# A change to a kernel

A Trainium2 kernel in Tile. Each change is traced through the code before it is run; then its result is given, and at the end why.

## The inputs

From the reference program:

~~~python
D_MODEL = 1024
BATCH = 1
SEQ = 256
DEPTH = 1
D_MIX = D_MODEL
HG_HEADS = 4
HG_DK = 128
HG_DV = 128
HG_WIDTH = HG_HEADS * HG_DV
HG_CHUNK = 64
SA_HEADS = 4
SA_HEAD_DIM = 64
SA_WIDTH = SA_HEADS * SA_HEAD_DIM
IDX_HEADS = 8
IDX_DIM = 32
IDX_TOPK_MAX = 256
IDX_TOPK_DIV = 4
Q_BLOCK = 128
CV_WIDTH = D_MIX - HG_WIDTH - SA_WIDTH
CV_WIDTH_FILTER = 31
D_FF = 4 * D_MODEL
N_MOD = 6
EPS = 1e-6
NEG_BIG = -1e30
TINY = 1e-30
IN_SIZES = (
    HG_HEADS * HG_DK,
    HG_HEADS * HG_DK,
    HG_WIDTH,
    HG_WIDTH,
    SA_WIDTH,
    SA_WIDTH,
    SA_WIDTH,
    IDX_HEADS * IDX_DIM,
    IDX_DIM,
    IDX_HEADS,
    2 * CV_WIDTH,
)
D_IN = sum(IN_SIZES)
DEPTH_2 = 2
CHUNK = 64
P_DIM = 256
MLA_HEADS = 8
MLA_NOPE = 64
MLA_ROPE = 32
MLA_V = 64
Q_LORA = 256
KV_LORA = 256
ROPE_BASE = 10000.0
SB_HEADS = 8
SB_DIM = 64
FOX_HEADS = 16
FOX_DIM = 64
D_FF_2 = ((-(-8 * D_MODEL // 3)) + 255) // 256 * 256
DEEPNORM_ALPHA = (2.0 * DEPTH_2) ** 0.25
N_EVEN = (DEPTH_2 + 1) // 2
def setup_inputs(seed=0):
    out = dict(first_inputs(seed))
    for name, value in second_inputs(seed + 1).items():
        if name != "x":
            out[name + "_2"] = value
    return out
def setup_inputs(seed=0):
    import zlib
    import numpy as np
    out = dict(_drawn_inputs(seed))
    spreads = {}
    factors = {'norm_mix_w': 5.028,
     'norm_mlp_w': 2.863,
     'hg_onorm_w': 8.0,
     'cv_b': 8.0,
     'cv_ln_w': 8.0,
     'cv_ln_b': 25.983,
     'a_q_norm_2': 8.0,
     'a_kv_norm_2': 8.0,
     'ple_b_gate_2': 8.0}
    for name, (base, spread) in spreads.items():
        noise = np.random.default_rng([zlib.crc32(name.encode()), seed]).standard_normal(out[name].shape)
        drawn = base * np.exp(spread * noise) if base else spread * noise
        out[name] = __import__('jax').numpy.asarray(drawn.astype(out[name].dtype))
    for name, factor in factors.items():
        out[name] = (out[name] * factor).astype(out[name].dtype)
    return out
~~~

## The kernel

This version passes the check below. Parts that the changes do not touch are left out, as marked.

~~~python
import math
from contextlib import ExitStack, contextmanager, nullcontext
from itertools import zip_longest
import numpy as np
import concourse.bass as bass
import concourse.tile as tile
from concourse import mybir
from concourse.masks import make_identity
F32 = mybir.dt.float32
F32R = mybir.dt.float32r
U8 = mybir.dt.uint8
AF = mybir.ActivationFunctionType
ALU = mybir.AluOpType
AX = mybir.AxisListType
PSUM = bass.MemoryType.PSUM
P = 128
T = 256
D = 1024
KT = 8
NEG = -1e30
TINY = 1e-30
ALPHA = 4.0 ** 0.25
N_MASK = 7
# ... lines 24 to 36 left out
class Net:
    def __init__(self, ctx, tc, a, out):
        self.ctx, self.tc, self.nc, self.a, self.out = ctx, tc, tc.nc, a, out
        self.const = ctx.enter_context(tc.tile_pool(name="const", bufs=1))
        self.wp = ctx.enter_context(tc.tile_pool(name="wp", bufs=1))
        self.xp = ctx.enter_context(tc.tile_pool(name="xp", bufs=1))
        self.sm = ctx.enter_context(tc.tile_pool(name="sm", bufs=4))
# ... lines 44 to 51 left out
    def nm(self, s):
        self.uid += 1
        return f"{s}_{self.uid}"
    def ps(self, ring="ps"):
        ring = self.rings.get(ring, ring)
        return self.pp.tile([P, 512], F32, tag=ring, name=self.nm(ring), bufs=self.ring_bufs)
    def psum(self, bufs, rings={}):
        self.rings = rings
        return self.tc.tile_pool(name=self.nm("psum"), bufs=bufs, space=PSUM, reuse_waits="tile")
    def side_ps(self):
        return self.ps(self.side_ring)
    def small(self, shape, tag, bufs=4, dt=F32):
        return self.sm.tile(shape, dt, tag=tag, name=self.nm(tag), bufs=bufs)
    SPLITS, RAWS, PARTS, RAWS0, EXTRA = 5, 7, 7, 8, 3
    def mat(self, name, lead):
        m = self.a[name][lead]
        return m[0] if len(m.shape) == 3 else m
    def piece(self, name, lead, r0, r1, c0, c1, split=True):
        self.plan.append((name, lead, r0, r1, c0, c1, split))
    def _load(self, i):
        name, lead, r0, r1, c0, c1, _ = self.plan[i]
        nk, n = (r1 - r0) // P, c1 - c0
        if i < self.start_pieces and name == "ada_w":
            r = self.phase.tile([P, 1024], F32, tag="raw0", name=self.nm("raw0"), bufs=self.RAWS0)[:, :nk * n]
        else:
            r = self.wp.tile([P, 1024], F32, tag="raw", name=self.nm("raw"), bufs=self.RAWS)[:, :nk * n]
        self.nc.sync.dma_start(out=r.rearrange("p (k c) -> p k c", k=nk),
                               in_=self.mat(name, lead)[r0:r1, c0:c1].rearrange("(k p) c -> p k c", p=P))
        self.raws[i] = r
    def _split(self, i):
# ... lines 82 to 93 left out
        pool, sfx, bufs = self.wp, "", self.PARTS
# ... lines 95 to 98 left out
        hi = pool.tile([P, 1024], F32R, tag="whi" + sfx, name=self.nm("whi"), bufs=bufs)[:, :nk * n]
        lo = pool.tile([P, 1024], F32R, tag="wlo" + sfx, name=self.nm("wlo"), bufs=bufs)[:, :nk * n]
        self.split(hi, lo, r)
        self.ready[i] = cols(hi), cols(lo)
    def weight(self, *key):
        i = self.used
        assert self.plan[i][:6] == key, (self.plan[i], key)
        self.used += 1
        self.prefetch(i + 1 + self.ahead)
        return self.ready.pop(i)
    def prefetch(self, n):
        while True:
            if self.splitted < min(self.loaded, n):
                self._split(self.splitted)
                self.splitted += 1
            elif self.loaded < min(len(self.plan), max(self.splitted + self.RAWS, min(self.splitted + self.RAWS + self.RAWS0, self.start_pieces))):
                self._load(self.loaded)
                self.loaded += 1
            else:
                break
    def up_keys(self, name, lead, c0, n=256):
        if n <= P:
            return [(name, lead, 0, D, c0, c0 + n)]
        return [(name, lead, r, r + 512, c0, c0 + n) for r in (0, 512)]
    def down_keys(self, name, lead, r0, n=256, c=D):
        return [(name, lead, r, r + P, 0, c) for r in range(r0, r0 + n, P)]
    def plan_all(self, keys, split=True):
        for k in keys:
            self.piece(*k, split)
    def fetch(self, keys):
        parts = [self.weight(*k) for k in keys]
        return sum((p[0] for p in parts), []), sum((p[1] for p in parts), [])
    def up_w(self, *a, **k):
        return self.fetch(self.up_keys(*a, **k))
    def down_w(self, *a, **k):
        return self.fetch(self.down_keys(*a, **k))
    def split(self, hi, lo, src):
        self.nc.scalar.copy(hi, src)
        self.nc.vector.tensor_tensor(lo, src, hi.bitcast(F32), op=ALU.subtract)
    @staticmethod
    def blocks(x, ks=range(KT)):
        return [x[0][:, k, :] for k in ks], [x[1][:, k, :] for k in ks]
    def ws(self, out, w, cols, x):
        wh, wl = w
        xh, xl = x
        mm = self.nc.tensor.matmul
        n = len(wh)
        for k in range(n):
            mm(out, wh[k][:, cols], xh[k], start=k == 0, stop=False)
            mm(out, wh[k][:, cols], xl[k], start=False, stop=False)
        for k in range(n):
            mm(out, wl[k][:, cols], xh[k], start=False, stop=k == n - 1)
    def as_(self, outs, x, ti, w, colss, st=True, sp=True):
        wh, wl = w
        xh, xl = x
        t = self.tsl(ti)
        mm = self.nc.tensor.matmul
        n = len(wh)
        for k in range(n):
            for s, xx in enumerate((xh, xl)):
                for o, c in zip(outs, colss):
                    mm(o, xx[k][:, t], wh[k][:, c], start=st and k == 0 and s == 0, stop=False)
        for k in range(n):
            for o, c in zip(outs, colss):
                last = mm(o, xh[k][:, t], wl[k][:, c], start=False, stop=sp and k == n - 1)
        return last.ins
    def rstd(self, out, var, eps, scale=1.0):
        nc = self.nc
        t = self.small([P, 1], "rs_t")
        nc.vector.tensor_scalar(t, var, scale, eps, op0=ALU.mult, op1=ALU.add)
        return nc.gpsimd.tensor_tensor(out, t, self.half, op=ALU.pow).ins
    def transpose_half(self, src, h, ring):
        p = self.ps(ring)
        for j in range(4):
            k = 4 * h + j
            self.nc.tensor.transpose(p[:, j * P:(j + 1) * P], src[:, k * P:(k + 1) * P], self.ident)
        return p.rearrange("p (k t) -> p k t", k=4)
    def tsl(self, ti):
        return slice(ti * P, (ti + 1) * P)
    def new_x(self):
        xh = self.xp.tile([P, KT, T], F32R, tag="xh", name=self.nm("xh"), bufs=2)
        xl = self.xp.tile([P, KT, T], F32R, tag="xl", name=self.nm("xl"), bufs=2)
        return xh, xl
    def square_sum(self, y):
        ss = self.small([P, 1], "n_ss")
        junk = self.big("xn", [P, D], bufs=2)
        self.nc.scalar.activation(out=junk, in_=y, func=AF.Square, accum_out=ss)
        return ss
    HALVES = (slice(0, 512), slice(512, D))
    def to_feature(self, src, ti, x, h, ring="ac"):
        ts, ks = self.tsl(ti), slice(4 * h, 4 * h + 4)
        p = self.transpose_half(src, h, ring)
        self.split(x[0][:, ks, ts], x[1][:, ks, ts], p)
# ... lines 192 to 244 left out
    def final_norm_tile(self, ti, x, g):
        rs = self.gated_residual(ti, 1)
        y = self.xtok[ti]
        for h in range(2):
            s = self.HALVES[h]
            self.nc.vector.scalar_tensor_tensor(y[:, s], y[:, s], rs, g[:, s], op0=ALU.mult, op1=ALU.mult)
            self.to_feature(y, ti, x, h)
    def load_vectors(self):
        nc, a = self.nc, self.a
        c = self.const
        self.ident = c.tile([P, P], F32, name="ident")
        make_identity(nc, self.ident)
        self.half = c.tile([P, 1], F32, name="half")
        nc.vector.memset(self.half, -0.5)
        self.ones = c.tile([P, P], F32, name="ones")
        nc.vector.memset(self.ones, 1.0)
        self.eps6 = c.tile([P, 1], F32, name="eps6")
        nc.vector.memset(self.eps6, 1e-6)
        self.sel = c.tile([P, P], F32, name="sel")
# ... lines 264 to 267 left out
    def group(self, items, name, queue):
        nc = self.nc
        rows = self.phase.tile([P, P], F32, tag="vrows", name=self.nm("vrows"), bufs=2)
# ... lines 271 to 278 left out
        def finish():
            p = self.ps()
            nc.tensor.transpose(p[:, :r], rows[:r, :], self.ident[:r, :r])
            t = self.const.tile([P, r], F32, name=name)
            nc.vector.tensor_copy(t, p[:, :r])
            for key, n in items:
                self.v[key] = t[:, pos[key]:pos[key] + n]
        return finish
    def more_vectors(self):
# ... lines 288 to 290 left out
        cw = self.phase.tile([P, 256], F32, name="cvrows")
# ... lines 292 to 295 left out
        self.rope = c.tile([P, 2, 2, 16], F32, name="rope")
        nc.gpsimd.dma_start(out=self.rope.rearrange("p a b c -> p (a b c)"), in_=a["rope"])
        m32 = self.phase.tile([P, N_MASK * 64], mybir.dt.int32, name="m32")
        nc.gpsimd.dma_start(out=m32, in_=a["masks"])
        self.bf = c.tile([16, 1], F32, name="bf")
# ... lines 301 to 309 left out
        w4 = self.phase.tile([P, 64, 1], F32, name="cvw4")
        nc.vector.tensor_copy(w4.rearrange("p a b -> p (a b)"), p[:, :64])
        eye = self.phase.tile([P, 1, 32], F32, name="eye")
# ... lines 313 to 315 left out
        self.cvs = self.xp.tile([P, 64, 32], F32, tag="rows", name="cvs", bufs=1)
        nc.gpsimd.tensor_tensor(self.cvs, eye.to_broadcast([P, 64, 32]), w4.to_broadcast([P, 64, 32]), op=ALU.mult)
        self.mask = c.tile([P, N_MASK, 64], U8, name="masks")
        with self.tc.issue_after(self.last_f):
            nc.vector.tensor_copy(self.mask.rearrange("p a b -> p (a b)"), m32)
        self.mlamask = c.tile([P, 3 * P], F32, name="mlamask")
        nc.gpsimd.memset(self.mlamask, 0.0)
        self.carry = c.tile([P, 3 * P], F32, name="carry")
# ... lines 324 to 331 left out
        self.rep = c.tile([32, P], F32, name="rep")
# ... lines 333 to 336 left out
    def advance(self, n=1):
        for _ in range(n):
            while len(self.active) < self.depth and self.sides:
                self.active.append(self.sides.pop(0))
            if not self.active:
                return
            g = self.active.pop(0)
            try:
                next(g)
                self.active.append(g)
            except StopIteration:
                pass
    @staticmethod
    def together(*gens):
        for _ in zip_longest(*gens):
            pass
    def drain(self, left=0):
        while len(self.active) + len(self.sides) > left:
            self.advance()
            if not left:
                self.prefetch(min(self.splitted + 1, self.used + self.PARTS))
    def weave(self, main, steps, depth=2):
        self.depth = depth
        for _ in main:
            self.advance(steps)
    def up_units(self, w, x, p):
        for i in range(2):
            self.ws(p[:, i, :], w, slice(i * P, (i + 1) * P), x)
            if i == 0:
                yield
    def tok_units(self, w, x, p, n=256):
        for ti in range(2):
            self.as_([p[:, ti, :]], x, ti, w, [slice(0, n)])
            if ti == 0:
                yield
    def bank(self, n=256, ring="ps"):
        return self.ps(ring)[:, :2 * n].rearrange("p (c t) -> p c t", c=2)
    def big(self, tag, shape, dt=F32, bufs=1):
        return self.phase.tile(shape, dt, tag=tag, name=self.nm(tag), bufs=bufs)
    def ada(self):
        nc, c = self.nc, self.const
        cs = self.small([P, 8], "cs", bufs=1)
        nc.scalar.activation(out=cs, in_=self.v["c"], func=AF.Sigmoid)
        ca = self.small([P, 8], "ca", bufs=1)
        nc.vector.tensor_mul(ca, cs, self.v["c"])
        self.cb = c.tile([P, 8, 32], F32, name="cb")
        nc.vector.tensor_copy(self.cb, ca.unsqueeze(2).to_broadcast([P, 8, 32]))
        self.modc = c.tile([P, 4, 8], F32, name="modc")
    def plan_ada(self, m, q):
        self.plan_all(self.up_keys("ada_w", 0, m * D + q * 256), False)
# ... lines 387 to 409 left out
    def gate_bias(self, m):
        self.nc.scalar.dma_start(out=self.grow[:, m // 3, :],
                                 in_=self.a["ada_b"][0][m * D:(m + 1) * D].partition_broadcast(P))
    def load_tokens(self):
        self.xtok = []
        for ti in range(2):
            t = self.xp.tile([P, D], F32, tag="xtok", name=self.nm("xtok"), bufs=2)
            self.nc.scalar.dma_start(out=t, in_=self.a["x"][0][self.tsl(ti), :])
            self.xtok.append(t)
    def first_norm(self):
        nc = self.nc
        self.xt1 = self.big("xt", [P, KT, T])
        for ti in range(2):
            y = self.xtok[ti]
            rs = self.small([P, 1], "n_rs")
            self.norm_pow = self.rstd(rs, self.square_sum(y), 1e-6, 1.0 / D)
            xn = self.big("xn", [P, D], bufs=2)
            nc.vector.tensor_scalar(xn, y, rs, None, op0=ALU.mult)
            for h in range(2):
                nc.scalar.copy(self.xt1[:, 4 * h:4 * h + 4, self.tsl(ti)], self.transpose_half(xn, h, "ac"))
    def modulate(self, x, q):
        nc = self.nc
        xh, xl = x
        for k in (2 * q, 2 * q + 1):
            f = self.big("xf", [P, T], bufs=3)
            self.last_f = nc.vector.tensor_scalar(f, self.xt1[:, k, :], self.modc[:, 1, k:k + 1],
                                                  self.modc[:, 0, k:k + 1], op0=ALU.mult, op1=ALU.add).ins
            self.split(xh[:, k, :], xl[:, k, :], f)
    WARM = 1
    FIRST = [(2816, 296), (512, 512), (0, 512)]
    def plan_start(self):
        for m in (1, 0):
            self.plan_ada(m, 0)
        for q in range(4):
            for i, (c0, n) in enumerate(self.FIRST):
                if i < 2 and q < 3:
                    self.plan_ada(1 - i, q + 1)
                self.piece("w_in", 0, 256 * q, 256 * q + 256, c0, c0 + n)
        self.start_pieces = len(self.plan)
    def start(self):
# ... lines 450 to 452 left out
        banks = [[self.pp.tile([P, 512], F32, tag=f"first{i}_{j}", name=f"first{i}_{j}", bufs=1)
# ... lines 454 to 491 left out
    HP = 32 + T
# ... lines 493 to 495 left out
    ADAS = [(m, q) for m in (3, 4, 2, 5) for q in range(4)]
    def plan_mix1(self):
        ada = list(self.ADAS)
        for (kind, g, c0), n in zip(self.MIX1, self.ADA1):
            self.plan_all(self.up_keys("w_in", 0, c0))
            for _ in range(n):
                self.plan_ada(*ada.pop(0))
        assert not ada
    def lower_bound(self):
# ... lines 505 to 513 left out
        self.lb = self.const.tile([P, 4], F32, name="lb")
        nc.vector.tensor_tensor(self.lb, lbe, lbe, op=ALU.subtract)
        self.lb1 = self.const.tile([P, 4], F32, name="lb1m")
# ... lines 517 to 553 left out
    def index_keys(self):
        nc, t = self.nc, self.t1
        p = self.ps("ac")
        nc.tensor.matmul(p[:, :T], self.rep, t.ikw[:32, :], start=True, stop=True)
        for ti in range(2):
            nc.tensor.transpose(p[:, T + ti * 40:T + ti * 40 + 40], t.ikw[:, self.tsl(ti)], self.ident[:40, :40])
        nc.scalar.copy(t.ik, p[:, :T])
        nc.vector.tensor_scalar(t.iw, p[:, T:T + 80].rearrange("p (a b) -> p a b", a=2)[:, :, 32:40], 8.0 ** -0.5,
                                None, op0=ALU.mult)
# ... lines 563 to 594 left out
    def wait_for(self, *keys):
        while not all(k in self.got for k in keys):
            yield
    def convolve(self):
# ... lines 599 to 617 left out
        self.grow = self.xp.tile([P, 2, D], F32, tag="rows", name="grow", bufs=1)
# ... lines 619 to 622 left out
        nc, big = self.nc, self.big
        mh, ml, acc = self.t1.mh, self.t1.ml, self.cacc
        p = self.side_ps()
        for ch in range(2):
            nc.tensor.matmul(p[:, :T], self.ones, acc[:, ch, :], start=ch == 0, stop=ch == 1)
        for ch in range(2):
            nc.vector.scalar_tensor_tensor(acc[:, ch, :], p[:, :T], -1.0 / 256, acc[:, ch, :], op0=ALU.mult, op1=ALU.add)
        sq = big("sg", [P, 2, T], bufs=2)
        nc.scalar.activation(out=sq, in_=acc, func=AF.Square)
        yield
        for ch in range(2):
            nc.tensor.matmul(p[:, T:2 * T], self.ones, sq[:, ch, :], start=ch == 0, stop=ch == 1)
        rs = big("lg", [P, 3 * P], bufs=2)[:, :T]
        nc.scalar.activation(out=rs, in_=p[:, T:2 * T], func=AF.Ln, scale=1.0 / 256, bias=self.eps6)
        nc.scalar.activation(out=rs, in_=rs, func=AF.Exp, scale=-0.5)
        for ch in range(2):
            nc.vector.tensor_mul(acc[:, ch, :], acc[:, ch, :], rs)
            nc.vector.tensor_scalar(acc[:, ch, :], acc[:, ch, :], self.v["cv_ln_w"][:, ch:ch + 1], self.v["cv_ln_b"][:, ch:ch + 1],
                                    op0=ALU.mult, op1=ALU.add)
        yield
        nc.scalar.activation(out=sq, in_=acc, func=AF.Sigmoid)
        nc.vector.tensor_mul(acc, acc, sq)
        self.split(mh[:, 6:8, :], ml[:, 6:8, :], acc)
    def hgrn(self, g):
        nc, big, t = self.nc, self.big, self.t1
        f, kk, q, qp, vt, hg, mh, ml = t.hf, t.hk, t.hq, t.hqp, t.vt, t.hg, t.mh, t.ml
        hs = slice(2 * g, 2 * g + 2)
        at = big(f"hat{g}", [P, 4, 64])
        nc.gpsimd.memset(at, 0.0)
        def level(lv, kt, qt):
            p = self.side_ps()
            for h in range(2):
                for c in range(4):
                    ts = slice(64 * c, 64 * c + 64)
                    o = 64 * (c % 2)
                    r = 64 * (2 * h + c // 2)
                    nc.tensor.matmul(p[o:o + 64, r:r + 64], kt[:, 2 * g + h, ts], qt[:, 2 * g + h, ts],
                                     start=True, stop=True)
            nc.vector.copy_predicated(at, self.mask[:, lv:lv + 1, :].to_broadcast([P, 4, 64]),
                                      p[:, :256].rearrange("p (g i) -> p g i", g=4))
        level(0, kk, q)
        yield
        tot = f[:, hs, :].rearrange("p h t -> p (h t)")
        qv = qp[:, hs, :].rearrange("p h t -> p (h t)")
        kv = kk[:, hs, :].rearrange("p h t -> p (h t)")
        for lv in range(6):
            b = 1 << lv
            level(1 + lv, kk, qp)
            yield
            n = 512 // (2 * b)
            tv = tot.rearrange("p (n two) -> p n two", two=2)
            q4 = qv.rearrange("p (n two b) -> p n two b", two=2, b=b)
            k4 = kv.rearrange("p (n two b) -> p n two b", two=2, b=b)
            nc.vector.tensor_tensor(q4[:, :, 1, :], q4[:, :, 1, :], tv[:, :, 0:1].to_broadcast([P, n, b]), op=ALU.mult)
            nc.vector.tensor_tensor(k4[:, :, 0, :], k4[:, :, 0, :], tv[:, :, 1:2].to_broadcast([P, n, b]), op=ALU.mult)
            nt = big(f"htot{g}_{lv % 2}", [P, 256 >> (lv % 2)])[:, :n]
            nc.vector.tensor_tensor(nt, tv[:, :, 0], tv[:, :, 1], op=ALU.mult)
            tot = nt
        t64 = tot.rearrange("p (h c) -> p h c", h=2)
        atf = f[:, hs, :].rearrange("p h (t i) -> p h t i", t=2)
        nc.gpsimd.memset(atf[64:128, :, :, 0:64], 0.0)
        at4 = at.rearrange("p (h t) i -> p h t i", h=2)
        nc.scalar.copy(atf[0:64, :, :, 0:64], at4[0:64])
        nc.scalar.copy(atf[64:128, :, :, 64:128], at4[64:128])
        p = self.side_ps()
        for h in range(2):
            for ti in range(2):
                r = 64 * (2 * h + ti)
                nc.tensor.matmul(p[0:64, r:r + 64], kk[:, 2 * g + h, P * ti:P * ti + 64],
                                 qp[:, 2 * g + h, P * ti + 64:P * ti + 128], start=True, stop=True)
        nc.scalar.copy(atf[0:64, :, :, 64:128], p[0:64, :256].rearrange("p (h t i) -> p h t i", h=2, t=2))
        yield
        nc.vector.tensor_tensor(qp[:, hs, 192:256], qp[:, hs, 192:256], t64[:, :, 2:3].to_broadcast([P, 2, 64]), op=ALU.mult)
        nc.vector.tensor_tensor(kk[:, hs, 0:64], kk[:, hs, 0:64], t64[:, :, 1:2].to_broadcast([P, 2, 64]), op=ALU.mult)
        for h in range(2):
            nc.tensor.matmul(p[:, 256 + P * h:256 + P * (h + 1)], kk[:, 2 * g + h, 0:P], qp[:, 2 * g + h, P:T],
                             start=True, stop=True)
        al = at.rearrange("p (h two) i -> p h (two i)", two=2)
        nc.scalar.copy(al, p[:, 256:].rearrange("p (h i) -> p h i", h=2))
        yield from self.wait_for(("hi", g), ("hg", g))
        o = q[:, hs, :]
        pv = self.bank(256, self.side_ring)
        for j in range(2):
            h = 2 * g + j
            vs = slice(P * h, P * (h + 1))
            nc.tensor.matmul(pv[:, j, 0:P], vt[:, 0, vs], atf[:, j, 0, :], start=True, stop=True)
            nc.tensor.matmul(pv[:, j, P:T], vt[:, 1, vs], atf[:, j, 1, :], start=True, stop=False)
            nc.tensor.matmul(pv[:, j, P:T], vt[:, 0, vs], al[:, j, :], start=False, stop=True)
        nc.scalar.copy(o, pv)
        rs = qp[:, hs, :]
        nc.scalar.activation(out=rs, in_=pv, func=AF.Square)
        yield
        p = self.side_ps()
        nc.tensor.matmul(p, self.ones, rs.rearrange("p h t -> p (h t)"), start=True, stop=True)
        r2 = kk[:, hs, :]
        nc.scalar.activation(out=r2, in_=p.rearrange("p (h t) -> p h t", h=2), func=AF.Ln, scale=1.0 / P, bias=self.eps6)
        nc.scalar.activation(out=r2, in_=r2, func=AF.Exp, scale=-0.5)
        for j in range(2):
            h = 2 * g + j
            nc.vector.scalar_tensor_tensor(o[:, j, :], o[:, j, :], self.v["hg_onorm_w"][:, h:h + 1], r2[:, j, :],
                                           op0=ALU.mult, op1=ALU.mult)
        nc.vector.tensor_mul(o, o, hg[:, hs, :])
        self.split(mh[:, hs, :], ml[:, hs, :], o)
    def dsa(self):
        nc, big, t = self.nc, self.big, self.t1
        iq, ik, iw, sq, sk, sv, mh, ml = t.iq, t.ik, t.iw, t.sq, t.sk, t.sv, t.mh, t.ml
        mask = big("dmask", [P, 3 * P])
        cols = (slice(0, P), slice(P, 3 * P))
        for ti in range(2):
            n = P * (ti + 1)
            sc = mask[:, cols[ti]]
            for h in range(8):
                r = 32 * (h % 4)
                p = self.side_ps()
                nc.tensor.matmul(p[:, :n], iq[r:r + 32, h // 4, self.tsl(ti)], ik[r:r + 32, :n], start=True, stop=True)
                rl = big("irl", [P, 256], bufs=2)
                nc.scalar.activation(out=rl[:, :n], in_=p[:, :n], func=AF.Relu, scale=32.0 ** -0.5)
                if h == 0:
                    nc.vector.tensor_scalar(sc, rl[:, :n], iw[:, ti, h:h + 1], None, op0=ALU.mult)
                else:
                    nc.vector.scalar_tensor_tensor(sc, rl[:, :n], iw[:, ti, h:h + 1], sc, op0=ALU.mult, op1=ALU.add)
                if h % 2:
                    yield
            nc.gpsimd.affine_select(out=sc, in_=sc, pattern=[[-1, n]], compare_op=ALU.is_ge, fill=NEG,
                                    base=ti * P, channel_multiplier=1)
            for r in range(8):
                m8 = self.small([P, 8], "m8", bufs=2)
                nc.vector.max(out=m8, in_=sc)
                nc.vector.match_replace(out=sc, in_to_replace=m8, in_values=sc, imm_value=-3e38)
                if r % 2:
                    yield
            nc.vector.tensor_scalar(sc, sc, -2e38, NEG, op0=ALU.is_gt, op1=ALU.mult)
            nc.gpsimd.affine_select(out=sc, in_=sc, pattern=[[-1, n]], compare_op=ALU.is_ge, fill=NEG,
                                    base=ti * P, channel_multiplier=1)
        yield from self.wait_for(("sv", 0))
        def logits(lg, p, j):
            nc.vector.scalar_tensor_tensor(lg, p, 0.125, mask, op0=ALU.mult, op1=ALU.add)
        for hp in range(2):
            yield from self.pair(lambda j: (sq[64 * j:64 * j + 64, hp, :], sk[64 * j:64 * j + 64, hp, :]), logits,
                                 lambda j, s: sv[:, s, 64 * (2 * hp + j):64 * (2 * hp + j) + 64], mh, ml, 4 + hp)
    COLS = (slice(0, P), slice(P, 3 * P))
    def scores(self, qk):
        p = self.side_ps()
        q, k = qk
        for ti in range(2):
            self.nc.tensor.matmul(p[:, self.COLS[ti]], q[:, self.tsl(ti)], k[:, :P * (ti + 1)], start=True, stop=True)
        return p[:, :3 * P]
    def softmax(self, lg):
        nc = self.nc
        pr = self.big("sm_p", [P, 3 * P], bufs=self.pbufs)
        mx = self.small([P, 2], "sm_m")
        su = self.small([P, 2], "sm_s")
        for ti in range(2):
            c = self.COLS[ti]
            nc.vector.tensor_reduce(mx[:, ti:ti + 1], lg[:, c], axis=AX.X, op=ALU.max, negate=True)
            nc.scalar.activation(out=pr[:, c], in_=lg[:, c], func=AF.Exp, bias=mx[:, ti:ti + 1],
                                 accum_out=su[:, ti:ti + 1])
        rc = self.small([P, 2], "sm_r")
        nc.vector.reciprocal(rc, su)
        for ti in range(2):
            c = self.COLS[ti]
            nc.vector.tensor_scalar(pr[:, c], pr[:, c], rc[:, ti:ti + 1], None, op0=ALU.mult)
        return pr
    def transposed(self, pr):
        nc = self.nc
        pt = self.side_ps()
        for b in range(3):
            nc.tensor.transpose(pt[:, b * P:(b + 1) * P], pr[:, b * P:(b + 1) * P], self.ident)
        st = self.big("av_t", [P, 3 * P], bufs=self.pbufs)
        nc.scalar.copy(st, pt[:, :3 * P])
        return st
    def values(self, sts, v, mh, ml, kt):
        nc = self.nc
        po = self.side_ps()
        o = [po[64 * j:64 * j + 64] for j in range(2)]
        for j in range(2):
            nc.tensor.matmul(o[j][:, 0:P], v(j, 0), sts[j][:, 0:P], start=True, stop=True)
        for j in range(2):
            nc.tensor.matmul(o[j][:, P:T], v(j, 0), sts[j][:, P:2 * P], start=True, stop=False)
        for j in range(2):
            nc.tensor.matmul(o[j][:, P:T], v(j, 1), sts[j][:, 2 * P:3 * P], start=False, stop=True)
        self.split(mh[:, kt, :], ml[:, kt, :], po[:, :T])
    def pair(self, qk, logits, v, mh, ml, kt, probs=None):
        ps = [self.scores(qk(j)) for j in range(2)]
        prs = []
        for j in range(2):
            if probs is None:
                lg = self.big("lg", [P, 3 * P], bufs=2)
                logits(lg, ps[j], j)
                prs.append(self.softmax(lg))
            else:
                prs.append(probs(ps[j]))
        yield
        sts = [self.transposed(pr) for pr in prs]
        yield
        self.values(sts, v, mh, ml, kt)
    def down(self, ti, xs, w, first, last):
        return self.as_(self.acc[ti], xs, ti, w, self.HALVES, st=first, sp=last)
    def new_acc(self):
        self.acc = [[self.ps("ac"), self.ps("ac")] for _ in range(2)]
    LATE = 3, 2
    def finish(self, ti):
        with self.tc.high_priority(offset=400):
            self.finish_tile(ti)
    def wout(self, name, ms, order):
        self.new_acc()
        n = len(order)
        late = []
        for i, k in enumerate(order):
            w = self.down_w(name, 0, k * 256)
            xs = self.blocks(ms, (2 * k, 2 * k + 1))
            last = self.down(0, xs, w, i == 0, i == n - 1)
            if i >= n - self.LATE[0]:
                late.append((xs, w))
            else:
                self.down(1, xs, w, i == 0, False)
        self.finish(0)
        with self.tc.issue_after(last):
            for i, (xs, w) in enumerate(late):
                self.down(1, xs, w, len(late) == n and i == 0, i == len(late) - 1)
        self.finish(1)
    def plan_wout(self, name, order):
        for k in order:
            self.plan_all(self.down_keys(name, 0, k * 256))
    def brows(self, *aps):
        t = self.xp.tile([P, 2, D], F32, tag="rows", name=self.nm("rows"), bufs=1)
        for k, ap in enumerate(aps):
            self.nc.scalar.dma_start(out=t[:, k, :], in_=ap.partition_broadcast(P))
        return [t[:, k, :] for k in range(len(aps))]
    def ff(self, n, up, name, lead, extra=None):
        pend = []
        for c in range(n + 1):
            if c == self.PLE_AT and extra:
                extra()
            if c < n:
                cur = up(c)
            if c > 0:
                if c == 1:
                    self.new_acc()
                w = self.down_w(name, lead, (c - 1) * 256)
                last = self.down(0, prev, w, c == 1, c == n)
                if c > n - self.LATE[1]:
                    pend.append((prev, w))
                else:
                    self.down(1, prev, w, c == 1, False)
            prev = cur
        self.finish(0)
        if extra and self.PLE_AT > n:
            extra()
        with self.tc.issue_after(last):
            for i, (h, w) in enumerate(pend):
                self.down(1, h, w, False, i == len(pend) - 1)
        self.finish(1)
    def ff_split(self, t):
        h = self.big("ff_h", [P, 2, T], F32R, bufs=4)
        l = self.big("ff_l", [P, 2, T], F32R, bufs=4)
        self.split(h, l, t)
        return self.blocks((h, l), range(2))
    def up_pair(self, w, x):
        p = self.bank()
        for _ in self.up_units(w, x, p):
            pass
        return p
    def token_first(self, ws, x):
        ps = [self.bank() for _ in ws]
        for ti in range(2):
            for p, w in zip(ps, ws):
                self.as_([p[:, ti, :]], x, ti, w, [slice(0, 256)])
            yield ti, [p[:, ti, :] for p in ps]
    def ff_token_first(self, ts):
        out = []
        for t in ts:
            p = self.bank()
            for ti in range(2):
                for k in range(2):
                    self.nc.tensor.transpose(p[:, k, self.tsl(ti)], t[:, ti, k * P:(k + 1) * P], self.ident)
            out.append(self.ff_split(p))
        return out
    def mlp(self, x):
        nc = self.nc
        x = self.blocks(x)
        ws = [self.up_w("mlp_w1", 0, c * 256) for c in range(2)]
        ts = [self.big("ff_r", [P, 2, T], bufs=2) for _ in ws]
        for ti, ps in self.token_first(ws, x):
            for t, p in zip(ts, ps):
                nc.scalar.activation(out=t[:, ti, :], in_=p, func=AF.Relu)
                nc.vector.tensor_mul(t[:, ti, :], t[:, ti, :], p)
        first = self.ff_token_first(ts)
        def up(c):
            if c < 2:
                return first[c]
            p = self.up_pair(self.up_w("mlp_w1", 0, c * 256), x)
            r = self.big("ff_r", [P, 2, T], bufs=2)
            nc.scalar.activation(out=r, in_=p, func=AF.Relu)
            nc.vector.tensor_mul(r, r, p)
            return self.ff_split(r)
        self.ff(16, up, "mlp_w2", 0)
    def plan_mlp(self):
        for c in range(2):
            self.plan_all(self.up_keys("mlp_w1", 0, c * 256))
        for c in range(17):
            if 2 <= c < 16:
                self.plan_all(self.up_keys("mlp_w1", 0, c * 256))
            if c > 0:
                self.plan_all(self.down_keys("mlp_w2", 0, (c - 1) * 256))
    PLE_AT = 12
    def swiglu(self, x, i):
        nc = self.nc
        x = self.blocks(x)
        ws = [self.up_w(n, i, 0) for n in ("ffn_w1_2", "ffn_w3_2")]
        t = self.big("ff_r", [P, 2, T], bufs=2)
        for ti, (p1, p3) in self.token_first(ws, x):
            nc.scalar.activation(out=t[:, ti, :], in_=p1, func=AF.Silu)
            nc.vector.tensor_mul(t[:, ti, :], t[:, ti, :], p3)
        first = self.ff_token_first([t])
        def up(c):
            if c == 0:
                return first[0]
            p1 = self.up_pair(self.up_w("ffn_w1_2", i, c * 256), x)
            r = self.big("ff_r", [P, 2, T], bufs=2)
            nc.scalar.activation(out=r, in_=p1, func=AF.Silu)
            p3 = self.up_pair(self.up_w("ffn_w3_2", i, c * 256), x)
            nc.vector.tensor_mul(r, r, p3)
            return self.ff_split(r)
        self.ff(11, up, "ffn_w2_2", i, lambda: self.ple_proj(i))
    def plan_swiglu(self, i):
        for c in range(13):
            if c == self.PLE_AT:
                self.piece("p_2", i, 0, T, 0, 256)
                self.plan_all(self.down_keys("ple_w_proj_2", i, 0))
            if c < 11:
                for n in ("ffn_w1_2", "ffn_w3_2"):
                    self.plan_all(self.up_keys(n, i, c * 256))
            if 0 < c < 12:
                self.plan_all(self.down_keys("ffn_w2_2", i, (c - 1) * 256))
    MIX2 = [("sbv", 0, 1568), ("cq", 0, 0), ("kv", 0, 256), ("kr", 0, 512), ("sbq", 0, 544), ("sbk", 0, 1056),
            ("uq", 0, 0), ("sbq", 1, 800), ("ukv", 0, 0), ("sbk", 1, 1312), ("sbv", 1, 1824)]
    def plan_mix2(self):
        for kind, g, c0 in self.MIX2:
            if kind == "uq":
                self.plan_all(self.down_keys("a_w_uq_2", 0, 0, c=768))
            elif kind == "ukv":
                self.plan_all(self.down_keys("a_w_ukv_2", 0, 0))
            else:
                self.plan_all(self.up_keys("a_w_in_2", 0, c0, 32 if kind == "kr" else 256))
    def latent_tile(self, p, ti, cn):
        nc = self.nc
        ss = self.small([P, 1], "n_ss")
        nc.scalar.activation(out=cn[:, ti, :], in_=p, func=AF.Square, accum_out=ss)
        rs = self.small([P, 1], "n_rs")
        self.rstd(rs, ss, 1e-6, 1.0 / 256)
        nc.vector.tensor_scalar(cn[:, ti, :], p, rs, None, op0=ALU.mult)
    def latent(self, cn, gain, tag):
        nc, big = self.nc, self.big
        pt = self.bank(256, "ac")
        for ti in range(2):
            for k in range(2):
                nc.tensor.transpose(pt[:, k, self.tsl(ti)], cn[:, ti, k * P:(k + 1) * P], self.ident)
        cf = big("lat", [P, 2, T], bufs=2)
        for k in range(2):
            nc.vector.tensor_scalar(cf[:, k, :], pt[:, k, :], gain[:, k:k + 1], None, op0=ALU.mult)
        ch = big(tag + "h", [P, 2, T], F32R)
        cl = big(tag + "l", [P, 2, T], F32R)
        self.split(ch, cl, cf)
        return self.blocks((ch, cl), range(2))
    def rotate(self, dst, src, hn):
        nc = self.nc
        sh = [P, hn, 16]
        for ti in range(2):
            t1 = self.big("rt1", [P, 8, 16], bufs=2)[:, :hn, :]
            cb = self.rope[:, ti, 0:1, :].to_broadcast(sh)
            sb = self.rope[:, ti, 1:2, :].to_broadcast(sh)
            x1, x2 = src[:, ti, :, 0:16], src[:, ti, :, 16:32]
            o1, o2 = dst[:, ti, :, 0:16], dst[:, ti, :, 16:32]
            nc.vector.tensor_tensor(t1, x2, sb, op=ALU.mult)
            nc.vector.tensor_tensor(o1, x1, cb, op=ALU.mult)
            nc.vector.tensor_tensor(o1, o1, t1, op=ALU.subtract)
            nc.vector.tensor_tensor(t1, x2, cb, op=ALU.mult)
            nc.vector.tensor_tensor(o2, x1, sb, op=ALU.mult)
            nc.vector.tensor_tensor(o2, o2, t1, op=ALU.add)
    def mix2(self, x):
        nc, big = self.nc, self.big
        mh, ml = self.ms = self.new_x()
        x = self.blocks(x)
        W = "a_w_in_2"
        sq = big("sbq", [P, 4, T])
        sk = big("sbk", [P, 4, T])
        sv = big("sbv", [P, 2, 512])
        qt = big("qt", [P, 2, 8, 96])
        ktk = big("ktk", [P, 2, 8, 96])
        va = big("va", [P, 2, 8, 64])
        ws = [self.up_w(W, 0, c0) for kind, g, c0 in self.MIX2[:2]]
        cn = big("lat", [P, 2, 256], bufs=2)
        for ti, (pv, pq) in self.token_first(ws, x):
            nc.scalar.copy(sv[:, ti, 0:256], pv)
            self.latent_tile(pq, ti, cn)
        cq = self.latent(cn, self.v["a_q_norm_2"], "cq")
        yield
        for kind, g, c0 in self.MIX2[2:]:
            if kind == "uq":
                w = self.down_w("a_w_uq_2", 0, 0, c=768)
# ... lines 1024 to 1094 left out
        def logits(lg, p, j):
            nc.vector.scalar_tensor_tensor(lg, p, sc, self.mlamask, op0=ALU.mult, op1=ALU.add)
# ... lines 1097 to 1117 left out
    def plan_mix3(self):
        W = "c_w_in_2"
        for g in range(2):
            self.plan_all(self.up_keys(W, 0, 2048 + 256 * g))
        self.plan_all(self.up_keys(W, 0, 3072, 16))
        for g in range(4):
            for b in (0, 1024) + ((2048,) if g > 1 else ()):
                self.plan_all(self.up_keys(W, 0, b + 256 * g))
    def mix3(self, x):
        nc, big = self.nc, self.big
        W = "c_w_in_2"
# ... lines 1129 to 1150 left out
        def decays():
            p = self.ps("ac")
            for ti in range(2):
                nc.tensor.transpose(p[:, 16 * ti:16 * ti + 16], dc[:, self.tsl(ti)], self.ident[:16, :16])
            nc.vector.tensor_copy(dtok, p[:, :32].rearrange("p (a b) -> p a b", a=2))
            nc.vector.tensor_scalar(dc, dc, -1.0, None, op0=ALU.mult)
            nc.gpsimd.dma_start(out=nd[0:1, :, :], in_=dc)
            nc.gpsimd.partition_broadcast(nd.rearrange("p h t -> p (h t)"), nd[0:1].rearrange("p h t -> p (h t)"))
# ... lines 1159 to 1180 left out
        def logits(lg, p, j):
            h = 2 * kt + j
            db = big("fx_db", [P, 3 * P], bufs=2)
            for ti in range(2):
                c = self.COLS[ti]
                nc.gpsimd.tensor_scalar(db[:, c], nd[:, h, :P * (ti + 1)], dtok[:, ti, h:h + 1], None, op0=ALU.add)
            for c in (0, 2 * P):
                nc.gpsimd.affine_select(out=db[:, c:c + P], in_=db[:, c:c + P], pattern=[[-1, P]],
                                        compare_op=ALU.is_ge, fill=NEG, base=0, channel_multiplier=1)
            nc.vector.tensor_tensor(lg, p, db, op=ALU.add)
        yield from self.pair(lambda j: (q[64 * j:64 * j + 64, hp, :], k[64 * j:64 * j + 64, hp, :]), logits,
                             lambda j, s: v[:, s, 64 * (2 * hp + j):64 * (2 * hp + j) + 64], mh, ml, kt)
    def ple_proj(self, i):
        xs, w = self.weight("p_2", i, 0, T, 0, 256), self.down_w("ple_w_proj_2", i, 0)
        self.plep = out = []
        for ti in range(2):
            o = self.big("ple_o", [P, D], bufs=2)
            for s in self.HALVES:
                p = self.ps()
                self.as_([p], xs, ti, w, [s])
                self.nc.scalar.copy(o[:, s], p)
            out.append(o)
    def plan_ple(self, i):
        for c in range(4):
            self.plan_all(self.up_keys("ple_w_gate_2", i, c * 256))
# ... lines 1206 to 1230 left out
    def more_parts(self, name):
        self.extra_until, self.ahead = self.ends[name], self.SPLITS + self.EXTRA
        yield
        self.extra_until, self.ahead = 0, self.SPLITS
    def new_phase(self, name):
        return self.tc.tile_pool(name=name, bufs=1, reuse_waits="tile")
    def sigmoid_tables(self):
        self.tc.keep_in_program_order(self.nc.scalar.preload_act_table_set("sigmoid_and_others"))
    def exp_log_tables(self):
        self.tc.keep_in_program_order(self.nc.scalar.preload_act_table_set("natural_log_exp_and_others"))
# ... lines 1241 to 1288 left out
        def finish(ti):
            if not y:
                y.append(n.new_x())
            n.final_norm_tile(ti, y[0], fg)
# ... lines 1293 to 1297 left out
    rows = n.brows(a["ln1_g_2"][i], a["ln1_b_2"][i])
# ... lines 1299 to 1314 left out
        def finish(ti):
            if not y:
                y.append(n.new_x())
            n.ln_tile(ti, y[0], *rows2)
# ... lines 1319 to 1321 left out
def body(tc, a, out):
    with ExitStack() as ctx:
        n = Net(ctx, tc, a, out)
        plan(n)
        x = run_block1(n)
        x = run_layer(n, 0, x)
        run_layer(n, 1, x)
_INS = ['x', 'c', 'ada_w', 'ada_b', 'norm_mix_w', 'norm_mlp_w', 'w_in', 'hg_lb_logits', 'hg_onorm_w', 'cv_w', 'cv_b',
# ... lines 1330 to 1332 left out
_OUTS = [((1, 256, 1024), 'float32')]
def kernel(**inputs):
# ... lines 1335 to 1345 left out
    for name, arr in named.items():
        arrays[f"in_{name}_dram"] = arr
        args[name] = nc.dram_tensor(f"in_{name}_dram", arr.shape, _mybir.dt.from_np(arr.dtype), kind="ExternalInput").ap()
    outs = []
    for i, (shape, dtype) in enumerate(_OUTS):
        dt = _mybir.dt.from_np(_np.dtype(dtype))
        outs.append(nc.dram_tensor(f"out_{i}_dram", shape, dt, kind="ExternalOutput").ap())
# ... lines 1353 to 1358 left out
~~~

## The check

Each version is built for the chip and then run in the instruction-level simulator with its race detector on. The run must end, and the outputs must be finite and agree with the reference within bounds. A version can fail by a data race, a semaphore race, a deadlock, NaN or inf, wrong values, a read of memory that it has not written, or a refusal by the build. The simulator fills memory that was never written with NaN and refuses most reads of bytes that still belong to an earlier tile. Tile gives a tile its slot at its first write; tiles of one tag take their slots in the order in which the code first writes them, while other ready work may be reordered; a deadlock over slots is found when the kernel is built.

## Change 1, to the kernel above

~~~diff
--- before.py
+++ after.py
@@ -820,7 +820,7 @@
         return self.as_(self.acc[ti], xs, ti, w, self.HALVES, st=first, sp=last)
     def new_acc(self):
         self.acc = [[self.ps("ac"), self.ps("ac")] for _ in range(2)]
-    LATE = 3, 2
+    LATE = 4, 2
     def finish(self, ti):
         with self.tc.high_priority(offset=400):
             self.finish_tile(ti)
~~~

### Trace

1. The diff has one hunk: `LATE = 3, 2` becomes `LATE = 4, 2`. `LATE[0]` is read only in `wout`; `LATE[1]`, read by `ff`, stays 2. The places touched are the split between immediate and late `self.down(1, ...)` calls, the start flag of `acc[1]`, the lifetimes of the `whi`/`wlo` tiles (tags of `PARTS` = 7 slots), and the order in which "ac" PSUM tiles are first written.

2. Size of `n` in `wout`. `xs = self.blocks(ms, (2 * k, 2 * k + 1))` takes two of the KT = 8 feature blocks per entry, and the mixed width is 1024, so a full order has four entries, n = 4. The order arguments themselves are in left-out lines. Before, `i >= n - 3` means i >= 1: one immediate call and three late ones. Now `i >= 0`: all four are late.

3. Does `acc[1]` still start its accumulation? The immediate call with `i == 0` never runs. The late loop passes `len(late) == n and i == 0`; with 4 == 4 the first late call has st=True. In `as_`, `start=st and k == 0 and s == 0` then clears each output bank, and the two outputs of `acc[1]` are separate tiles of 512 columns, one bank each. The last late call has i = 3 == len(late) - 1, so sp=True. Each of the four weight groups is added once, so the sum is complete and no value fault arises here.

4. PSUM order. `acc[1]` used to be first written at i = 0, before `finish(0)`. It is now first written after it. `finish(0)` takes "ac" tiles by `transpose_half`, so those come ahead of `acc[1]` in the tag. Can that be circular? The transposes depend on `acc[0]` through the residual, and `acc[0]` is released by the reads in `finish(0)`; none of these needs `acc[1]`. The ring may delay `acc[1]`, but no cycle shows among the printed lines.

5. Weight slots. `down_keys` yields one key per 128 rows, so `self.down_w(name, 0, k * 256)` fetches two pieces, each a [P, 1024] pair in `whi` and `wlo`. Call the eight pieces w0 to w7. Trip 0 uses w0, w1; trip 1 w2, w3; trip 3 w6, w7. Held for the late loop before the change: w2 to w7, six pieces, within `PARTS` = 7, while w0 and w1 are released after their immediate `down(1)`. Held now: w0 to w7, eight pieces.

6. Can w7 get a slot? With seven slots, w0 to w6 fill them and w7 needs w0's. The last reader of w0 is `self.down(1, xs, w, ...)` for late entry 0. That call is inside `with self.tc.issue_after(last):`, where `last` is the final matmul of `down(0)` at trip 3. That matmul reads `wl` of w7: with n = 4 blocks in `as_`, k = 2 and 3 are w6 and w7 halves of the stationary/moving products.

7. Correction to step 6: in `as_` for a `wout` group, `n = len(wh)` is two, because each piece holds one 128-row block; k = 0 is w6 and k = 1 is w7. The last matmul still reads w7's `lo`. So w7's first write waits for w0's release, w0's release waits for late call 0, late call 0 waits for `last`, and `last` waits for w7. This is a closed cycle on seven slots.

8. Does another pool open it? `EXTRA = 3`, and `more_parts` sets `extra_until` and `ahead = self.SPLITS + self.EXTRA`; `_split` has `pool, sfx, bufs = self.wp, "", self.PARTS`, and the lines after that, which could pick extra slots, are left out. If every `wout` ran inside such a region and those lines gave the last piece an extra slot, up to ten slots would hold eight pieces. Where the regions lie is in `run_block1` and `run_layer`, also left out. The printed default is seven, and a single `wout` outside the region suffices for the cycle.

9. Raw staging does not help: `RAWS` only holds unsplit data, and the matmuls read the split tiles. Space does not grow, as no `bufs` changes. The `ff` path is unaltered.

10. Weighing: the accumulation flags and PSUM order close. The remaining fault is the slot cycle on `whi`/`wlo`, certain wherever only seven parts exist and found at build. The open question is the unseen reach of the extra parts. The forecast is a deadlock.

Verdict before the run: it deadlocks (chance of passing: 34 in 100).

### Result

The version deadlocked.

~~~text
DeadlockException: Deadlock detected!
Tile rows_1043_5755 (needed by I-5756, InstDMACopy from kernel.py::850) is waiting for a slot of tag 'rows' of pool 'xp' (bufs=1); all of that tag's slots are held by rows_745_4343.
Tile whi_1004_5547 (needed by I-5549, InstTensorCopy from kernel.py::136) is waiting for a slot of tag 'whi' of pool 'wp' (bufs=7); all of that tag's slots are held by whi_860_4987, whi_867_5029, whi_870_5035, whi_906_5183, whi_909_5189, whi_927_5301, whi_934_5321.
Tile raw_1015_5581 (needed by I-5582, InstDMACopy from kernel.py::78) is waiting for a slot of tag 'raw' of pool 'wp' (bufs=7); all of that tag's slots are held by raw_1008_5555, raw_1009_5557, raw_1012_5563, raw_862_4991, raw_869_5033, raw_929_5305, raw_936_5325.
If the tiles on a line above must be live at the same time, raise bufs= for their tag or give some of them another tag.
  line 1353, in kernel: with _tile.TileContext(nc) as tc:
~~~

## Trying a fix

Step 7 found this cycle: `whi_1004` is likely w7, and the seven held `whi` tiles w0 to w6. The `raw` and `rows` lines likely follow from it. An eighth `PARTS` slot is needed; two fewer `RAWS` pay for its `whi` and `wlo` tiles.

~~~diff
--- before.py
+++ after.py
@@ -63,5 +63,5 @@
     def small(self, shape, tag, bufs=4, dt=F32):
         return self.sm.tile(shape, dt, tag=tag, name=self.nm(tag), bufs=bufs)
-    SPLITS, RAWS, PARTS, RAWS0, EXTRA = 5, 7, 7, 8, 3
+    SPLITS, RAWS, PARTS, RAWS0, EXTRA = 5, 5, 8, 8, 3
     def mat(self, name, lead):
         m = self.a[name][lead]
~~~

Eight slots hold w0 to w7, so `last` can issue, late call 0 can run and w0 can be released. The pool `wp` gains two 4 KiB tiles and loses two, so its total stays. Five raw slots are the new risk, above all for unsplit `ada_w` pieces in left-out code; each raw tile should still wait only on earlier pieces. A left-out use of the counts could break this. A pass is likely. Chance of passing: 80 in 100.

The patched version passed the check.

The run confirms that eight part slots open the cycle and that five raw slots suffice; the patched version was not run on a chip. The patch cures the fault for the check: all four late calls and `issue_after(last)` stay. It gives up two slots of load-ahead in `RAWS`. The tile identities and the raw-slot forecast leaned on left-out lines. The cut in `RAWS` was not tested alone.

## Why change 1 failed

The rule, from the message and the printed code: tiles which must be live together may not outnumber their tag's slots. Before the change, the first trip's immediate `down(1)` read w0 and w1 without waiting for `last`. That left six pieces for the late loop in seven slots, so the last piece could still be split. The first value of `LATE` removed that margin; the second governs `ff`, which the message does not implicate.

On a chip. The build stops while the instructions are being ordered, so no program exists and nothing reaches a chip.

The trace in hindsight. The forecast of a deadlock was right. Steps 5 and 7 decided it. Step 6 is false in "with n = 4 blocks in `as_`, k = 2 and 3": `fetch` joins two pieces of one block each, so `as_` runs k = 0 and 1. Step 7 itself replaced that, and the cycle stands. Step 8's doubt about the extra parts is settled for this cycle alone: the message names the plain tag, so the extra parts did not open it. That step and step 2's order length leaned on left-out lines. Step 4's "ac" order makes no cycle without the shortage of part slots: the patched version keeps that order and passes.

To carry over. When a change defers more work behind an `issue_after` edge, count every tile that must stay live until the edge's source has run, the source's own operands included, against the slots of its tag.
